# A change to a kernel

A Trainium2 kernel in raw Bass for eight cores. Each change is traced through the code before it is run; then its result is given, and at the end why.

## The inputs

From the reference program:

~~~python
D_MODEL = 1024
BATCH = 1
SEQ = 1024
DEPTH = 1
MIX_WIDTH = 2 * D_MODEL
HEAD_DIM = 128
GDN_HEADS = 6
MLSTM_HEADS = 6
MEM_HEADS = 4
GDN_W = GDN_HEADS * HEAD_DIM
MLSTM_W = MLSTM_HEADS * HEAD_DIM
MEM_W = MEM_HEADS * HEAD_DIM
N_MEM = 256
CONV_WIDTH = 4
CHUNK = 64
EPS = 1e-6
SPLITS = [GDN_W, GDN_W, GDN_W, GDN_HEADS, GDN_HEADS, GDN_W,
          MLSTM_W, MLSTM_W, MLSTM_W, MLSTM_HEADS, MLSTM_HEADS, MLSTM_W, MLSTM_W,
          MEM_W, MEM_W]
IN_COLS = 4 * GDN_W + 2 * GDN_HEADS + 5 * MLSTM_W + 2 * MLSTM_HEADS + 2 * MEM_W
kernel_name = 'hybrid_gdn_mlstm_memxattn_block'
_drawn_inputs = setup_inputs
def setup_inputs(seed: int = 0) -> dict:
    key = jax.random.key(seed)
    ks = jax.random.split(key, 16)
    f32 = jnp.float32
    nrm = jax.random.normal
    x = nrm(ks[0], (BATCH, SEQ, D_MODEL), f32)
    mem = nrm(ks[1], (BATCH, N_MEM, D_MODEL), f32)
    norm_g = 1.0 + 0.02 * nrm(ks[2], (DEPTH, D_MODEL), f32)
    w_in = nrm(ks[3], (DEPTH, D_MODEL, IN_COLS), f32) * D_MODEL ** -0.5
    conv_w = nrm(ks[4], (DEPTH, CONV_WIDTH, 3 * GDN_W), f32) * CONV_WIDTH ** -0.5
    gdn_a_log = jnp.log(jax.random.uniform(ks[5], (DEPTH, GDN_HEADS), f32, minval=1.0, maxval=16.0))
    dt = jnp.exp(jax.random.uniform(ks[6], (DEPTH, GDN_HEADS), f32,
                                    minval=math_log(1e-3), maxval=math_log(1e-1)))
    gdn_dt_bias = dt + jnp.log(-jnp.expm1(-dt))
    gdn_norm_g = 1.0 + 0.02 * nrm(ks[7], (DEPTH, HEAD_DIM), f32)
    mlstm_i_bias = 0.1 * nrm(ks[8], (DEPTH, MLSTM_HEADS), f32)
    mlstm_f_bias = jax.random.uniform(ks[9], (DEPTH, MLSTM_HEADS), f32, minval=3.0, maxval=6.0)
    mlstm_norm_g = 1.0 + 0.02 * nrm(ks[10], (DEPTH, MLSTM_HEADS, HEAD_DIM), f32)
    mem_norm_g = 1.0 + 0.02 * nrm(ks[11], (DEPTH, D_MODEL), f32)
    w_mem_kv = nrm(ks[12], (DEPTH, D_MODEL, 2 * MEM_W), f32) * D_MODEL ** -0.5
    w_out = nrm(ks[13], (DEPTH, MIX_WIDTH, D_MODEL), f32) * MIX_WIDTH ** -0.5
    final_norm_g = 1.0 + 0.02 * nrm(ks[14], (D_MODEL,), f32)
    return {'x': x, 'mem': mem, 'norm_g': norm_g, 'w_in': w_in, 'conv_w': conv_w,
            'gdn_a_log': gdn_a_log, 'gdn_dt_bias': gdn_dt_bias, 'gdn_norm_g': gdn_norm_g,
            'mlstm_i_bias': mlstm_i_bias, 'mlstm_f_bias': mlstm_f_bias, 'mlstm_norm_g': mlstm_norm_g,
            'mem_norm_g': mem_norm_g, 'w_mem_kv': w_mem_kv, 'w_out': w_out,
            'final_norm_g': final_norm_g}
def setup_inputs(seed=0):
    import zlib
    import numpy as np
    out = dict(_drawn_inputs(seed))
    spreads = {}
    factors = {'norm_g': 2.989,
     'gdn_a_log': 3.04,
     'gdn_norm_g': 136.571,
     'mlstm_i_bias': 64.0,
     'mlstm_norm_g': 149.86,
     'mem_norm_g': 36.602,
     'final_norm_g': 23.864}
    for name, (base, spread) in spreads.items():
        noise = np.random.default_rng([zlib.crc32(name.encode()), seed]).standard_normal(out[name].shape)
        drawn = base * np.exp(spread * noise) if base else spread * noise
        out[name] = __import__('jax').numpy.asarray(drawn.astype(out[name].dtype))
    for name, factor in factors.items():
        out[name] = (out[name] * factor).astype(out[name].dtype)
    return out
~~~

## The kernel

This version passes the check below. Parts that the changes do not touch are left out, as marked.

~~~python
from contextlib import ExitStack
import concourse.bass as bass
import numpy as np
from concourse import mybir
F32 = mybir.dt.float32
F32R = mybir.dt.float32r
ALU = mybir.AluOpType
ACT = mybir.ActivationFunctionType
AX = mybir.AxisListType
CORES = 8
P = 128
D_MODEL = 1024
SEQ = 1024
N_MEM = 256
MIX = 2 * D_MODEL
KT = D_MODEL // P
NC = SEQ // P
OWN = NC - 1
HALF = 512
GH, MH, XH = 6, 6, 4
GW, MW, XW = GH * P, MH * P, XH * P
EPS = 1e-6
SCALE = float(P) ** -0.5
# ... lines 24 to 28 left out
UNIT = KT * TERMS
P_GDN, P_MLSTM, PARAMS = 72, 73, 73 + MH
LEVELS = 7
BLOCK_LEVEL = 4
BLOCK = 1 << BLOCK_LEVEL
BLOCKS = P // BLOCK
ABOVE = LEVELS - BLOCK_LEVEL
WCOLS = 256
RING = 4
# ... lines 38 to 43 stand in the diff
QCOLS = PAST + P
GATES = 4 * GH
R_MI, R_MF, R_GA, R_GB = 0, 1, 2, 3
T_G, T_E, T_F, T_L, T_X, T_NE, NTAB = 0, 1, 2, 3, 4, 5, 6
O_GZ, O_MQ, O_XQ, O_MO, O_MZ, O_XZ, O_COLS = [int(v) for v in np.cumsum([0, GW, MW, XW, MW, MW, XW])]
KV, GATE, GK, GQ, MK, OWNP, WOUT = "kv", "gate", "gk", "gq", "mk", "own", "out"
def own_slots(first, width):
    return [(OWNP, c // WCOLS) for c in range(first, first + width, WCOLS)]
GZ, MQ, MO, MZ, XQ, XZ = (own_slots(c, w) for c, w in
                          ((O_GZ, GW), (O_MQ, MW), (O_MO, MW), (O_MZ, MW), (O_XQ, XW), (O_XZ, XW)))
BEFORE = [(GATE, 0), (GK, 0), (KV, 0), (KV, 1), (KV, 2), (KV, 3), XQ[0], XQ[1], (GQ, 0)]
# ... lines 55 to 62 left out
SLOTS = BEFORE + [s for p in PHASE for s in p]
# ... lines 64 to 71 left out
TICKS = {GATE: 2, KV: 1, GK: 2, GQ: 1, MK: 1, OWNP: 1}
# ... lines 73 to 76 left out
UNITS = FIRST_SIX + units_of([(s, k, n) for s, (k, n) in enumerate(SLOTS) if 2 <= s < FIRST_OUT])
# ... lines 78 to 82 left out
def split_after():
    ends = list(np.cumsum([TICKS[u[1]] * UNIT for u in UNITS]))
    units = {s: [i for i, u in enumerate(UNITS) if u[0] == s] for s in range(len(SLOTS))}
    out, last = {}, 0
# ... lines 87 to 93 stand in the diff
        out.setdefault(last, []).append(s)
    return out
def loaded(slot):
    return 16 * sum(LOADS[SLOTS[s][0]] for s in range(slot % RING, slot + 1, RING))
def unit_of(kind, n, part):
    return next(i for i, u in enumerate(UNITS) if u[1:] == (kind, n, part))
SPLITS = split_after()
QUARTERS = 4
# ... lines 102 to 117 left out
def ends_of(p):
    a, b = phase_units(p)
    ends, t = [], 0
# ... lines 121 to 124 left out
def plan(p):
    first, ends = phase_units(p)[0], ends_of(p)
# ... lines 127 to 138 left out
class Steps:
    def __init__(self, eng, sem):
        self.eng, self.sem, self.n = eng, sem, 0
    def done(self, ins):
        self.n += 1
        ins.then_inc(self.sem, 1)
        self.eng.wait_ge(self.sem, self.n)
def build(nc, x, live, away, mem, norm_g, w_in, conv_w, a_log, dt_bias, gdn_g, i_bias, f_bias, mlstm_g,
          mem_g, w_kv, w_out, final_g, out, cut, inverse):
    ctx = ExitStack()
    with ctx:
# ... lines 150 to 152 left out
        def sb(name, shape, dt=F32, offset=None):
            if offset is None:
                offset = place[0]
                place[0] += size_of(shape)
            return nc.alloc_sbuf_tensor_at(name, shape, dt, offset=offset)
        def sem(name):
            return ctx.enter_context(nc.semaphore(name))
        def over(ap, n):
            return ap.unsqueeze(2).broadcast_to([P, ap.shape[1], n])
        def each(ap, n):
            return ap.unsqueeze(1).broadcast_to([P, n, ap.shape[1]])
        ident = sb("ident", [P, P])
        upper = sb("upper", [P, P])
# ... lines 166 to 176 left out
        g_hi = sb("g_hi", [P, NC], F32R)
        g_lo = sb("g_lo", [P, NC])
# ... lines 179 to 199 left out
        ones = sb("ones", [P, P], offset=place[0])
# ... lines 201 to 227 left out
        early_end = place[0]
# ... lines 229 to 238 left out
        gu_his = [sb(f"gu_hi{i}", [P, NC, P], F32R, offset=at) for i, at in enumerate((fk_at, minv_at))]
        gu_lo = sb("gu_lo", [P, NC, P], F32R, offset=raw_at + 4 * LEAD)
        flat = lambda t: t[:, :, :].rearrange("p a b -> p (a b)")
        spot = [work_at]
        def early(name, shape, dt=F32):
            t = sb(name, shape, dt, offset=spot[0])
            spot[0] += size_of(shape)
            assert spot[0] <= early_end, name
# ... lines 247 to 249 left out
        x_tok = sb("x_tok", [P, 2, D_MODEL], offset=gdn_at)
        g_rows = sb("g_rows", [P, 2, D_MODEL], offset=ex_at)
        x_in = sb("x_in", [P, 3, D_MODEL], offset=minv_at)
# ... lines 253 to 259 stand in the diff
        gate_w = w_raw[:, 0, :, 0:GATES]
        spot = [mkq_at]
# ... lines 262 to 266 left out
        f_t = early("f_t", [P, NC, MH])
        i_t = early("i_t", [P, NC, MH])
# ... lines 269 to 271 left out
        probs_at = work_at + size_of(qraw.shape) + size_of(qt.shape) + 4 * (O_COLS - 2 * SEQ)
        probs = sb("probs", [P, XH, N_MEM], offset=probs_at)
        probs_t = sb("probs_t", [P, 2 * XH, P], offset=probs_at + 4 * SEQ)
        xqt = sb("xqt", [P, XH, P], offset=mkq_at)
        mx_hi = sb("mx_hi", [P, len(MIXED), P], F32R, offset=gdn_at)
        mx_lo = sb("mx_lo", [P, len(MIXED), P], F32R, offset=raw_at)
        x_own = sb("x_own", [P, D_MODEL], offset=ex_at)
        fg_row = sb("fg_row", [P, D_MODEL], offset=fk_at)
        y = sb("y", [P, D_MODEL], offset=minv_at + 4 * SEQ)
# ... lines 281 to 287 stand in the diff
            q_conv q_silu q_turned q_sq q_pair q_sse q_rq
            g_cut g_cut_out g_blocks g_binv g_binv_out g_back g_mt0 g_a g_x g_b g_m g_c g_mt g_ks g_r g_y g_z g_up g_s g_qs g_cq g_att g_o g_osq g_oms g_ors g_done
# ... lines 290 to 293 left out
        S = {n: sem(n) for n in names}
# ... lines 295 to 330 left out
        def out_part(i):
            bank, first = ((0, 0), (0, WCOLS), (1, 0), (7, 0))[i]
# ... lines 333 to 338 left out
        def _(sp):
            def load(s):
                kind, n = SLOTS[s]
                place = s % RING
                if s >= RING:
                    sp.wait_ge(S["unit_done"], last_unit(s - RING))
                if kind == GATE:
                    for first, col in ((G_A, R_GA * GH), (M_I, R_MI * GH)):
                        sp.dma_start(gate_w[:, :, col:col + 2 * GH], w_cols[:, :, first:first + 2 * GH])\
                            .then_inc(w_loaded[place], 16)
                    return
                if kind in (GK, MK):
                    for i, first in enumerate((G_K, G_V) if kind == GK else (M_K, M_V)):
                        sp.dma_start(w_raw[:, place, :, i * P:(i + 1) * P],
                                     w_cols[:, :, first + n * P:first + (n + 1) * P]).then_inc(w_loaded[place], 16)
                    return
                if kind == KV:
                    src = kv_cols[:, :, n * WCOLS:(n + 1) * WCOLS]
                elif kind == WOUT:
                    r, i = divmod(n, GROUPS)
                    heads = MIXED[r * KT:(r + 1) * KT]
                    cut = next(j for j in range(1, KT) if heads[j] != heads[j - 1] + 1)
                    for a, b in ((0, cut), (cut, KT)):
                        sp.dma_start(w_raw[:, place, a:b, :],
                                     wo_rows[:, heads[a]:heads[a] + b - a, i * WCOLS:(i + 1) * WCOLS])\
                            .then_inc(w_loaded[place], 16)
                    return
                else:
                    c = n * WCOLS
                    if kind == GQ:
                        first = G_Q + c
                    elif c < O_XQ:
                        first = G_Z + c
                    elif c < O_MO:
                        first = X_Q + c - O_XQ
                    elif c < O_XZ:
                        first = M_O + c - O_MO
                    else:
                        first = X_Z + c - O_XZ
                    src = w_cols[:, :, first:first + WCOLS]
                sp.dma_start(w_raw[:, place, :, :], src).then_inc(w_loaded[place], 16)
            def x_tile(i):
                src, t = TILES[i]
# ... lines 382 to 399 stand in the diff
                n = conv_w.shape[1] // P
                sp.dma_start(param_rows[r * n:(r + 1) * n, :], conv_w[r].rearrange("(b p) -> b p", p=P))\
                    .then_inc(S["params_loaded"], 16)
            assert taps == 72
            sp.dma_start(param_rows[taps:taps + 1, :], gdn_g.rearrange("(a p) -> a p", a=1)).then_inc(S["params_loaded"], 16)
            sp.dma_start(param_rows[taps + 1:taps + 1 + MH, :], mlstm_g).then_inc(S["params_loaded"], 16)
# ... lines 406 to 411 left out
            sp.dma_start(live_t[:, :], live).then_inc(S["window_loaded"], 16)
            sp.dma_start(away_t[:, :], away).then_inc(S["window_loaded"], 16)
# ... lines 414 to 420 left out
            def cut_out(h):
                sp.wait_ge(S["g_cut"], h + 1)
                sp.dma_start(by_tokens(cut), by_rows[:, :, :]).then_inc(S["g_cut_out"], 16)
                sp.wait_ge(S["g_cut_out"], 16 * (h + 1))
                if h:
                    sp.wait_ge(S["g_att"], h)
                sp.dma_start(b_pairs[:, :, :], cut).then_inc(S["g_blocks"], 16)
            loads(last_unit(1))
            cut_out(0)
            for h in range(GH):
                cum = plan(h)
                loads(cum["d1"][1] if h else last_unit(3))
                sp.wait_ge(S["g_binv"], h + 1)
                sp.dma_start(inverse, b_inv[:, :, :]).then_inc(S["g_binv_out"], 16)
                sp.wait_ge(S["g_binv_out"], 16 * (h + 1))
                sp.dma_start(by_rows[:, :, :], by_tokens(inverse)).then_inc(S["g_back"], 16)
# ... lines 437 to 440 left out
            sp.wait_ge(S["g_c"], (ABOVE + 1) * GH)
            sp.dma_start(x_own[:, :], x[OWN * P:SEQ, :]).then_inc(S["o_loaded"], 16)
            sp.dma_start(fg_row[:, :], final_g.partition_broadcast(P)).then_inc(S["o_loaded"], 16)
            for s in range(FIRST_OUT + RING, len(SLOTS)):
                load(s)
            for i in range(2):
                cols = slice(i * HALF, (i + 1) * HALF)
                sp.wait_ge(S["o_out"], i + 1)
                sp.dma_start(out[:, cols], y[:, cols]).then_inc(S["o_st"], 16)
            sp.wait_ge(S["o_st"], 32)
        @block.gpsimd
        def _(pool):
# ... lines 453 to 488 left out
            for i in range(NC + 2):
# ... lines 490 to 498 left out
                if i in range(3, 3 + ABOVE):
                    level_masks(BLOCK_LEVEL + i - 3)
            def decays_lo(h):
                pool.wait_ge(S["g_tab"], h + 1)
                if h:
# ... lines 504 to 513 stand in the diff
                pool.wait_ge(S["g_sse"], h + 1)
                pool.tensor_tensor(sm[:, 1, :], sm[:, 0, :], minus_half[:, 0:NC], ALU.pow).then_inc(S["g_rk"], 1)
            def finish(h):
# ... lines 517 to 521 left out
            def gdn(h):
# ... lines 523 to 528 left out
                if h + 1 < GH:
                    decays_hi(h + 1)
                pool.wait_ge(S["q_sse"], h + 1)
                pool.tensor_tensor(sm[:, 9, 0:1], sm[:, 8, 0:1], minus_half[:, 0:1], ALU.pow).then_inc(S["q_rq"], 1)
                if h + 1 < GH:
                    key_norms(h + 1)
# ... lines 535 to 541 stand in the diff
            finish(GH - 1)
            pool.wait_ge(S["o_ms"], 1)
            pool.tensor_tensor(sm[:, 28, 0:1], sm[:, 27, 0:1], minus_half[:, 0:1], ALU.pow).then_inc(S["o_rs"], 1)
        @block.scalar
        def _(act):
            chain = Steps(act, S["act_chain"])
            def square(i):
                act.wait_ge(S[f"x_loaded{i % 3}"], 16 * (i // 3 + 1))
                if i:
                    act.wait_ge(S["x_square"], i)
                act.activation(raw[:, 1, LEAD:], x_in[:, i % 3, :], ACT.Square,
                               accum_out=ss_tiles[:, i:i + 1]).then_inc(S["x_square"], 1)
# ... lines 554 to 560 left out
            def split_hi(s):
                act.wait_ge(w_loaded[s % RING], loaded(s))
                cols = slice(0, GATES if SLOTS[s][0] == GATE else WCOLS)
                act.activation(w_hi[:, s % RING, :, cols], w_raw[:, s % RING, :, cols], ACT.Copy).then_inc(w_hi_done, 1)
            def unit_copy(i):
                s, kind, n, part = UNITS[i]
                bank = i % 2
                act.wait_ge(S["unit_done"], i + 1)
                if kind == GATE:
                    act.wait_ge(S["gate_bias"], 1)
# ... lines 571 to 577 stand in the diff
                elif kind == GK:
                    b, half = divmod(part, 2)
                    if n:
# ... lines 581 to 584 left out
                    act.activation(raw[:, b, LEAD + half * HALF:LEAD + (half + 1) * HALF], ps[:, bank, :], ACT.Copy)\
                        .then_inc(S["unit_out"], 1)
                elif kind == GQ:
                    if n:
                        act.wait_ge(S["q_conv"], 2 * n)
                    act.activation(qraw[:, part, :], ps[:, bank, WCOLS - QCOLS:WCOLS], ACT.Copy).then_inc(S["unit_out"], 1)
# ... lines 591 to 595 left out
                elif part < OWN:
# ... lines 597 to 600 left out
                    act.activation(vx[:, part % 2, 0:P], ps[:, bank, P:2 * P], ACT.Copy).then_inc(S["unit_out"], 1)
                else:
# ... lines 603 to 608 left out
                    act.activation(mstate[:, :], ps[:, 7, 0:P + 1], ACT.Copy).then_inc(S["m_state"], 1)
# ... lines 610 to 612 left out
            def advance(upto):
                while st[0] < upto:
                    unit_copy(st[0])
                    st[0] += 1
            act.wait_ge(S["g_sent"], 1)
            act.activation(g_rows[:, 1, :], ps[:, 2:4, :].rearrange("p a b -> p (a b)"), ACT.Copy).then_inc(S["g_kept"], 1)
            square(0)
            square(1)
            for i in range(NC):
# ... lines 622 to 633 stand in the diff
            advance(3)
            def first_tap(h, b):
                act.wait_ge(S["unit_out"], unit_of(GK, h, 2 * b + 1) + 1)
                act.activation(flat((kcs, vcs)[b][h % 2]), raw[:, b, FIRST:FIRST + SEQ], ACT.Copy,
                               scale=params[:, GH * (b + 1) + h:GH * (b + 1) + h + 1]).then_inc(S["g_tap"], 1)
            def conv_gate(h, b):
                act.wait_ge(S["g_conv"], 2 * h + b + 1)
                act.activation(flat((kcs, vcs)[b][h % 2]), flat((kcs, vcs)[b][h % 2]), ACT.Silu).then_inc(S["g_silu"], 1)
            def decay_exp(h):
                for half in range(2):
                    act.wait_ge(S["g_decay"], 2 * h + half + 1)
                    act.activation(ex[:, 4 * half:4 * half + 4, :],
                                   ps[:, 4 + half, :].rearrange("p (c t) -> p c t", c=4), ACT.Exp).then_inc(S["g_exp"], 1)
            def keys(h):
                for half in range(2):
                    act.wait_ge(S["g_kt"], 2 * h + half + 1)
                    act.activation(fks[h % 2][:, 4 * half:4 * half + 4, :],
                                   ps[:, key_bank(h) + half, :].rearrange("p (c t) -> p c t", c=4), ACT.Copy).then_inc(S["g_fk"], 1)
                for c in range(NC):
                    act.wait_ge(S["g_fk"], 2 * h + c // 4 + 1)
                    act.activation(raw[:, 0, LEAD + c * P:LEAD + (c + 1) * P], fks[h % 2][:, c, :], ACT.Square,
                                   accum_out=sm[:, 0, c:c + 1]).then_inc(S["g_sq"], 1)
            def turned_rows(dst):
                act.activation(dst, ps[0:MH, 2:4, :].rearrange("p a b -> p (a b)"), ACT.Copy).then_inc(S["gate_kept"], 1)
            turned_gates = ps[:, 2, 0:NC * GATES].rearrange("p (c g r) -> p c g r", c=NC, g=4)
            act.wait_ge(S["gate_turned"], 1)
            chain.done(act.activation(e_t[:, :, :, :], turned_gates[:, :, R_MF:R_GA + 1, :], ACT.Abs))
            act.activation(e_t[:, :, :, :], e_t[:, :, :, :], ACT.Exp, scale=-1.0).then_inc(S["gate_act"], 1)
# ... lines 662 to 693 stand in the diff
                           ps[:, 3, 0:3 * 48].rearrange("p (k h c) -> p k h c", k=3, h=MH), ACT.Exp)\
                .then_inc(S["gate_exp"], 1)
            advance(before(8)[1])
            act.wait_ge(S["x_qt"], 1)
            act.activation(flat(xqt), ps[:, 2, :], ACT.Copy).then_inc(S["x_qc"], 1)
            advance(before(len(BEFORE))[1])
            act.wait_ge(S["x_sc"], 2)
            act.wait_ge(S["x_nb"], 1)
            for h in range(XH):
                act.activation(probs[:, h, :], ps[:, 2 + h // 2, (h % 2) * N_MEM:(h % 2 + 1) * N_MEM], ACT.Exp,
                               scale=SCALE, bias=sm[:, 30, h:h + 1], accum_out=sm[:, 31, h:h + 1]).then_inc(S["x_p"], 1)
# ... lines 705 to 709 left out
            def m_first(h):
                act.wait_ge(S["m_turned"], h + 1)
                act.activation(flat(mkq), ps[:, m_bank(h), 0:2 * P], ACT.Copy).then_inc(S["m_kq"], 1)
# ... lines 713 to 731 left out
            def turned_hi(q):
                act.wait_ge(S["t_turned"], q + 1)
                for first, n, gain in gained(q):
                    ins = act.activation(mx_hi[:, first:first + n, :], turned(q, first, n), ACT.Copy,
                                         scale=1.0 if gain is None else params[:, gain:gain + 1])
                ins.then_inc(S["t_hi"], 1)
            def gdn(h):
# ... lines 739 to 754 left out
                act.wait_ge(S["g_c"], (ABOVE + 1) * h + 1)
                for half in range(2):
                    act.activation(minv_t[:, 4 * half:4 * half + 4, :],
                                   ps[:, 4 + half, :].rearrange("p (c t) -> p c t", c=4), ACT.Copy).then_inc(S["g_mt0"], 1)
# ... lines 759 to 795 left out
                act.activation(og[:, :], ps[:, 4, 0:P], ACT.Copy, scale=tab[:, h, T_E, OWN:NC]).then_inc(S["g_cq"], 1)
                act.wait_ge(S["g_o"], h + 1)
                act.wait_ge(S["q_sq"], h + 1)
                if h == GH - 1:
                    act.wait_ge(S["m_hsq"], MH)
# ... lines 801 to 813 left out
        def _(dve):
            chain = Steps(dve, S["dve_chain"])
            quarters = [0]
            def lo_quarters(upto, most=QUARTERS * len(SLOTS)):
                upto = min(upto, quarters[0] + most)
                while quarters[0] < upto:
                    s, q = divmod(quarters[0], QUARTERS)
                    dve.wait_ge(w_hi_done, s + 1)
                    at = (slice(0, P), s % RING, slice(q * KT // QUARTERS, (q + 1) * KT // QUARTERS),
                          slice(0, GATES if SLOTS[s][0] == GATE else WCOLS))
                    ins = dve.tensor_tensor(w_lo[at], w_raw[at], w_hi[at].bitcast(F32), ALU.subtract)
                    if q == QUARTERS - 1:
                        ins.then_inc(w_split, 1)
                    quarters[0] += 1
            def split_lo(s):
                lo_quarters(QUARTERS * (s + 1))
# ... lines 830 to 832 left out
            def scale(i):
                if i >= 2:
                    dve.wait_ge(S["x_turned"], 2 * (i - 1))
                dve.wait_ge(S["x_rstd"], i + 1)
                dve.scalar_tensor_tensor(out=x_tok[:, i % 2, :], in0=x_in[:, i % 3, :],
                                         scalar=rstd_tiles[:, i:i + 1], in1=g_rows[:, 1 if i < NC else 0, :],
                                         op0=ALU.mult, op1=ALU.mult).then_inc(S["x_scaled"], 1)
            def low(i):
                hi, lo = (xn_hi, xn_lo) if i < NC else (mem_hi, mem_lo)
                cols = slice(i % NC * P, (i % NC + 1) * P)
                for q in range(2):
                    dve.wait_ge(S["x_hi"], 2 * i + q + 1)
                    dve.tensor_tensor(lo[:, 4 * q:4 * q + 4, cols],
# ... lines 846 to 869 stand in the diff
                if tap == 1:
                    dve.wait_ge(S["g_tap"], 2 * h + b + 1)
# ... lines 872 to 875 left out
                ins = dve.scalar_tensor_tensor(out=dst, in0=raw[:, b, FIRST + tap:FIRST + tap + SEQ],
                                               scalar=params[:, col:col + 1], in1=dst, op0=ALU.mult, op1=ALU.add)
                if tap < 3:
                    ins.then_inc(S["dve_chain"], 1)
                    chain.n += 1
                    taken[b] = chain.n
                else:
                    ins.then_inc(S["g_conv"], 1)
            def log_decays(h):
                chain.done(dve.tensor_copy(g_hi[:, :], tab[:, h, T_G, :]))
                dve.tensor_tensor(g_lo[:, :], tab[:, h, T_G, :], g_hi[:, :].bitcast(F32), ALU.subtract).then_inc(S["g_tab"], 1)
            gates = ps[:, 2, 0:NC * GATES].rearrange("p (c g r) -> p c g r", c=NC, g=4)
            dve.wait_ge(S["gate_act"], 1)
            dve.tensor_scalar(u_t[:, :, :, :], e_t[:, :, :, :], 1.0, None, ALU.add).then_inc(S["gate_u"], 1)
            dve.wait_ge(S["gate_u"], 1)
            chain.done(dve.scalar_tensor_tensor(out=e_t[:, :, :, :], in0=u_t[:, :, :, :], scalar=1.0, in1=e_t[:, :, :, :],
                                                op0=ALU.subtract, op1=ALU.subtract))
            dve.wait_ge(S["gate_act"], 2)
            chain.done(dve.tensor_scalar(eb_t[:, :, :], eb_t[:, :, :], 1.0, None, ALU.add))
            dve.reciprocal(tab[:, 0:GH, T_X, :].rearrange("p h c -> p c h"), eb_t[:, :, :])
            dve.wait_ge(S["gate_act"], 3)
# ... lines 897 to 900 left out
            chain.done(dve.scalar_tensor_tensor(out=tab[:, 0:GH, T_G, :].rearrange("p h c -> p c h"), in0=sp_t[:, :, 1, :],
                                                scalar=-1.0, in1=each(a_exp[:, :], NC), op0=ALU.mult, op1=ALU.mult))
            log_decays(0)
            dve.wait_ge(S["window_loaded"], 32)
            dve.scalar_tensor_tensor(out=f_t[:, :, :], in0=sp_t[:, :, 0, :], scalar=-1.0, in1=over(live_t[:, :], MH),
                                     op0=ALU.mult, op1=ALU.mult)
            chain.done(dve.tensor_tensor(i_t[:, :, :], gates[:, :, R_MI, :], over(live_t[:, :], MH), ALU.mult))
            dve.tensor_tensor(i_t[:, :, :], i_t[:, :, :], over(away_t[:, :], MH), ALU.add).then_inc(S["gate_in"], 1)
# ... lines 909 to 925 stand in the diff
                    .then_inc(S["gate_diff"], 1)
                chain.done(dve.tensor_tensor(f_t[:, :, :], f_t[:, :, :], m_past, ALU.add))
                dve.tensor_tensor(tab[:, GH:, T_G, :].rearrange("p h c -> p c h"), f_t[:, :, :], m_now, ALU.subtract)\
                    .then_inc(S["gate_tab"], 1)
# ... lines 930 to 951 left out
            def key_squares(h):
# ... lines 953 to 955 left out
                dve.tensor_tensor(pair_qs[h % 2][:, :], ex[:, OWN, :], upper[:, :], ALU.mult).then_inc(S["g_exu"], 1)
# ... lines 957 to 964 left out
            def pairs(h, half):
                dve.wait_ge(S["g_kk"], 2 * h + half + 1)
                for c in range(4 * half, 4 * half + 4):
                    ins = dve.scalar_tensor_tensor(out=ex[:, c, :], in0=ps[:, 4 + half, (c % 4) * P:(c % 4 + 1) * P],
                                                   scalar=sm[:, weight_row(h), c:c + 1], in1=ex[:, c, :],
                                                   op0=ALU.mult, op1=ALU.mult)
                ins.then_inc(S["g_pair"], 1)
            def cut_blocks(h):
                dve.wait_ge(S["g_pair"], 2 * h + 2)
                if h:
                    dve.wait_ge(S["g_m"], ABOVE * (h - 1) + 1)
# ... lines 976 to 986 left out
            def m_start(h):
                dve.tensor_scalar(mdm[:, :], upper[:, :], tab[:, GH + h, T_G, OWN:NC], None, ALU.mult).then_inc(S["m_gu"], 1)
# ... lines 989 to 1015 left out
            def turned_lo(q):
                dve.wait_ge(S["t_hi"], q + 1)
                for first, n, gain in gained(q):
                    hi = mx_hi[:, first:first + n, :].bitcast(F32)
                    if gain is None:
                        ins = dve.tensor_tensor(mx_lo[:, first:first + n, :], turned(q, first, n), hi, ALU.subtract)
                    else:
                        ins = dve.scalar_tensor_tensor(out=mx_lo[:, first:first + n, :], in0=turned(q, first, n),
                                                       scalar=params[:, gain:gain + 1], in1=hi, op0=ALU.mult,
                                                       op1=ALU.subtract)
                ins.then_inc(S["t_lo"], 1)
# ... lines 1027 to 1037 left out
            def query(h):
# ... lines 1039 to 1043 left out
                for tap in range(1, 4):
                    col = 18 * tap + h
                    ins = dve.scalar_tensor_tensor(out=qt[:, i, :], in0=qraw[:, i, tap:tap + P], scalar=params[:, col:col + 1],
# ... lines 1047 to 1049 left out
                ins.then_inc(S["q_conv"], 1)
            def new_values(h):
                for half in range(2):
                    c4 = slice(4 * half, 4 * half + 4)
                    dve.wait_ge(S["g_vt"], 2 * h + half + 1)
                    dve.tensor_tensor(vcs[h % 2][:, c4, :], ps[:, 4 + half, :].rearrange("p (c t) -> p c t", c=4),
                                      over(sm[:, 4, c4], P), ALU.mult).then_inc(S["g_nv"], 1)
            def inverted(h):
                chain.done(dve.tensor_copy(b_inv[:, :, :], block_ident[:, :, :]))
                dve.wait_ge(S["g_blocks"], 16 * (h + 1))
                for k in range(BLOCK - 1):
                    below = BLOCK - 1 - k
                    row = b_inv[:, k, 0:k + 1].unsqueeze(1).broadcast_to([NC * BLOCKS, below, k + 1])
# ... lines 1063 to 1067 left out
                    ins = dve.tensor_tensor(target, target, step, ALU.add)
                    if k < BLOCK - 2:
                        chain.done(ins)
                ins.then_inc(S["g_binv"], 1)
# ... lines 1072 to 1082 left out
            def masked_back(h):
                dve.wait_ge(S["g_back"], 16 * (h + 1))
                dve.tensor_tensor(minvs[h % 2][:, :, :].rearrange("p c (g j) -> p c g j", g=BLOCKS),
                                  by_rows[:, :, :].unsqueeze(2).broadcast_to([P, NC, BLOCKS, BLOCK]),
                                  block_mask[:, :, :].unsqueeze(1).broadcast_to([P, NC, BLOCKS, BLOCK]), ALU.mult)\
# ... lines 1088 to 1100 stand in the diff
                    split_lo(9)
                    x_divided()
                    next_keys(0)
# ... lines 1104 to 1164 left out
            def gdn(h):
# ... lines 1166 to 1170 left out
                for l in range(BLOCK_LEVEL, LEVELS):
                    b, n = 1 << l, l - BLOCK_LEVEL
                    spare(cum, f"t{l - 1}" if n else "d2", f"b{l}", 4 if n == 0 else 2)
                    dve.wait_ge(S["g_a"], ABOVE * h + n + 1)
# ... lines 1175 to 1178 left out
                    if n:
                        dve.wait_ge(S["g_c"], (ABOVE + 1) * h + n + 1)
# ... lines 1181 to 1195 left out
                for c in range(NC):
# ... lines 1197 to 1206 left out
                    if c < OWN:
                        dve.wait_ge(S["g_up"], 7 * h + c + 1)
                        if c == 0:
                            ins = dve.tensor_copy(state[:, :], ps[:, 6, 0:P])
                        else:
                            ins = dve.scalar_tensor_tensor(out=state[:, :], in0=state[:, :], scalar=tab[:, h, T_L, c:c + 1],
                                                           in1=ps[:, 6, 0:P], op0=ALU.mult, op1=ALU.add)
                        ins.then_inc(S["g_s"], 1)
# ... lines 1215 to 1249 left out
        def _(pe):
# ... lines 1251 to 1262 left out
            def feed(i):
                _, _, n, part = UNITS[i]
# ... lines 1265 to 1267 left out
                pe.matmul(ps[:, 7, 0:P + 1], kend[:, part % 2, :], vx[:, part % 2, :], start=(part == 0),
                          stop=(part == OWN - 1)).then_inc(S["m_fed"], 1)
            st = {"unit": 0, "product": 0, "ticks": 0, "out": 0}
            def project(upto):
                while st["ticks"] < upto:
                    i, j = st["unit"], st["product"]
                    s, kind, n, part = UNITS[i]
                    bank = i % 2
                    if j == 0:
                        if part == 0:
                            pe.wait_ge(w_split, s + 1)
                        if kind in (GATE, GK) and n == 0:
# ... lines 1280 to 1287 stand in the diff
                        mm = by_dims(ps[0:GATES, bank, :], *weights(s, 0, GATES), *tokens(part * HALF, HALF), j)
                    elif kind == KV and n < 2:
                        mm = by_dims(ps[:, bank, 0:N_MEM], *weights(s, part * P, P), mem_hi, mem_lo, j)
                    elif kind == KV:
                        cols = slice(part * P, (part + 1) * P)
                        mm = by_tokens(ps[:, bank, 0:WCOLS], *weights(s), mem_hi[:, :, cols], mem_lo[:, :, cols], j)
                    elif kind == GK:
                        b, half = divmod(part, 2)
                        mm = by_dims(ps[:, bank, :], *weights(s, b * P, P), *tokens(half * HALF, HALF), j)
                    elif kind == GQ:
                        mm = by_dims(ps[:, bank, 0:WCOLS], *weights(s, part * P, P), *tokens(SEQ - WCOLS, WCOLS), j)
                    else:
                        t = part if kind == MK else OWN
                        mm = by_tokens(ps[:, bank, 0:WCOLS], *weights(s), *tokens(t * P, P), j)
                    st["ticks"] += TICKS[kind]
                    st["product"] += 1
                    if j == UNIT - 1:
                        mm.then_inc(S["unit_done"], 1)
                        st["unit"], st["product"] = i + 1, 0
                        if kind == MK and part:
                            feed(i - 1)
            def turn_tile(i):
                if i >= 2:
                    pe.wait_ge(S["x_lo"], 2 * (i - 1))
                pe.wait_ge(S["x_scaled"], i + 1)
                for q in range(2):
                    for k in range(4):
                        mm = pe.transpose(ps[:, 4 + 2 * (i % 2) + q, k * P:(k + 1) * P],
                                          x_tok[:, i % 2, (4 * q + k) * P:(4 * q + k + 1) * P], ident[:, :])
                    mm.then_inc(S["x_turned"], 1)
            def rows_of(src):
                for c in range(NC):
                    mm = pe.transpose(ps[0:MH, 2 + c // 4, (c % 4) * P:(c % 4 + 1) * P], src[:, c, :], ident[:, :])
                mm.then_inc(S["gate_rows"], 1)
            def table_sums(first):
                for i, lhs in enumerate((upper, later, ones)):
                    mm = pe.matmul(ps[:, 3, i * 48:(i + 1) * 48], lhs[:, :], tab[:, first:first + GH, T_G, :],
# ... lines 1325 to 1337 stand in the diff
            turn_tile(6)
# ... lines 1339 to 1361 stand in the diff
                                       g[:, 4 * half:4 * half + 4, :].rearrange("p c t -> p (c t)"),
                                       start=(part == 0), stop=(part == 1))
                    mm.then_inc(S["g_decay"], 1)
            def keys(h):
                pe.wait_ge(S["g_silu"], 2 * h + 1)
                pe.wait_ge(S["g_exp"], 2 * h + 2)
                for half in range(2):
                    for c in range(4 * half, 4 * half + 4):
                        mm = pe.transpose(ps[:, key_bank(h) + half, (c % 4) * P:(c % 4 + 1) * P], kcs[h % 2][:, c, :],
                                          ident[:, :])
                    mm.then_inc(S["g_kt"], 1)
            def key_pairs(h):
                kc = kcs[h % 2]
                for half in range(2):
                    pe.wait_ge(S["g_fk"], 2 * h + half + 1)
                    for c in range(4 * half, 4 * half + 4):
                        mm = pe.matmul(ps[:, 4 + half, (c % 4) * P:(c % 4 + 1) * P], kc[:, c, :], kc[:, c, :],
                                       start=(c % 4 == 0), stop=(c % 4 == 3), skip_group_check=True)
                    mm.then_inc(S["g_kk"], 1)
            def values(h):
# ... lines 1382 to 1384 left out
                for half in range(2):
                    pe.wait_ge(S["g_pair"], 2 * h + half + 1)
                    for c in range(4 * half, 4 * half + 4):
# ... lines 1388 to 1404 stand in the diff
                for c in range(NC):
# ... lines 1406 to 1414 stand in the diff
            pe.wait_ge(S["unit_out"], before(8)[1])
            pe.wait_ge(S["gate_exp"], 2)
# ... lines 1417 to 1419 left out
            project(before(8)[0] + 28)
# ... lines 1421 to 1428 left out
            def m_turn(h):
# ... lines 1430 to 1434 left out
                bank = m_bank(h)
                pe.matmul(ps[:, bank, 2 * P:3 * P], later_r[:, :].bitcast(F32), mdm[:, :], start=True, stop=True)
                pe.transpose(ps[:, bank, 0:P], mkown[:, :], ident[:, :])
                pe.transpose(ps[:, bank, P:2 * P], own_of(O_MQ, h), ident[:, :]).then_inc(S["m_turned"], 1)
# ... lines 1439 to 1619 left out
def kernel(**inputs):
# ... lines 1621 to 1627 left out
    for core in range(CORES):
        before = SEQ - (core + 1) * P
        window = np.zeros_like(x)
        window[before:] = x[:SEQ - before]
        row = np.arange(SEQ)
# ... lines 1633 to 1641 left out
~~~

## The check

Each version is built for the chip and then run in the instruction-level simulator with its race detector on. The run must end, and the outputs must be finite and agree with the reference within bounds. A version can fail by a data race, a semaphore race, a deadlock, NaN or inf, wrong values, a read of memory that it has not written, or a refusal by the build. The simulator fills memory that was never written with NaN and refuses most reads of bytes that still belong to an earlier tile.

## Change 1, to the kernel above

~~~diff
--- before.py
+++ after.py
@@ -38,6 +38,7 @@
 DECAYS, TURN, PRODUCTS = 0, 2, 4
 LOAD_TICKS = 45
 SPLIT_TICKS = 70
+HEAD_SPLIT_TICKS = 120
 PAST = 3
 LEAD = 8
 FIRST = LEAD - PAST
@@ -87,7 +88,7 @@
     for s in range(RING, FIRST_OUT + RING - 1):
         final = (units[s] or [len(UNITS)])[0] - 1
         came = ends[units[s - RING][-1]] + LOAD_TICKS if units[s - RING] else 0
-        needed = ends[final] - SPLIT_TICKS
+        needed = ends[final] - (HEAD_SPLIT_TICKS if s < len(BEFORE) else SPLIT_TICKS)
         fit = [i for i in range(last, final + 1) if ends[i] >= came]
         early = [i for i in fit if ends[i] <= needed]
         last = early[-1] if early else fit[0] if fit else final
@@ -253,7 +254,7 @@
         norm_in = sb("norm_in", [1, D_MODEL], offset=raw_at + 4 * LEAD)
         mem_in = sb("mem_in", [1, D_MODEL], offset=early_end + 4 * SEQ)
         gz = sb("gz", [GATES, SEQ], offset=early_end + 4 * SEQ)
-        f_rows = sb("f_rows", [MH, SEQ], offset=early_end)
+        f_rows = sb("f_rows", [MH, SEQ], offset=early_end + 4 * SEQ)
         m_rows = sb("m_rows", [MH, SEQ + 8], offset=minv_at + 4 * SEQ)
         gu_lo_0 = sb("gu_lo_0", [P, NC, P], F32R, offset=minv_at)
         masked_0 = sb("masked_0", [P, NC, P], offset=minv_at)
@@ -281,7 +282,7 @@
         y_sq = own[:, 0:D_MODEL]
         ps = nc.alloc_psum_tensor("ps", [P, 8, HALF], F32)
         names = """consts tiny x_loaded0 x_loaded1 x_loaded2 x_square x_rstd x_scaled x_turned x_hi
-            x_lo params_loaded grows g_sent g_kept window_loaded gate_bias gate_act gate_u gate_turned gate_tab gate_sum
+            x_lo params_loaded grows grows_mem g_sent g_gu_first g_kept window_loaded gate_bias gate_act gate_u gate_turned gate_tab gate_sum
             gate_exp gate_in gate_rows gate_kept gate_m gate_back gate_diff gate_m_tab gate_ea params_turned params_out tables
             unit_done unit_out
             g_tab g_gu g_decay g_exp g_exu g_tap g_conv g_silu g_kt g_fk g_sq g_sse g_rk g_w g_kk g_pair g_vt g_nv
@@ -382,18 +383,18 @@
                 if i >= 3:
                     sp.wait_ge(S["x_scaled"], i - 2)
                 sp.dma_start(x_in[:, i % 3, :], src[t * P:(t + 1) * P, :]).then_inc(S[f"x_loaded{i % 3}"], 16)
-            for g, at in ((norm_g, norm_in), (mem_g, mem_in)):
-                sp.dma_start(at[:, :], g.rearrange("(a d) -> a d", a=1)).then_inc(S["grows"], 16)
+            for g, at, row in ((norm_g, norm_in, "grows"), (mem_g, mem_in, "grows_mem")):
+                sp.dma_start(at[:, :], g.rearrange("(a d) -> a d", a=1)).then_inc(S[row], 16)
             x_tile(0)
             x_tile(1)
             x_tile(2)
             load(0)
+            load(1)
             x_tile(3)
             for src, group, col in ((dt_bias, R_GA, 1), (i_bias, R_MI, 1), (f_bias, R_MF, 1)):
                 sp.dma_start(gcol[group * GH:(group + 1) * GH, col:col + 1], src.rearrange("(h a) -> h a", a=1))\
                     .then_inc(S["tiny"], 16)
             sp.dma_start(a_exp[:, :], a_log.partition_broadcast(P)).then_inc(S["tiny"], 16)
-            load(1)
             x_tile(4)
             taps = conv_w.shape[0] * conv_w.shape[1] // P
             for r in range(conv_w.shape[0]):
@@ -504,10 +505,10 @@
                     pool.wait_ge(S["g_conv"], 2 * h + 1)
                 else:
                     pool.wait_ge(S["x_scaled"], NC + 2)
-                pool.tensor_tensor((gu_lo if h else gu_lo_0)[:, :, :], each(upper[:, :], NC), over(g_lo[:, :], P), ALU.mult)
+                pool.tensor_tensor((gu_lo if h else gu_lo_0)[:, :, :], each(upper[:, :], NC), over(g_lo[:, :], P), ALU.mult)\
+                    .then_inc(S["g_gu"], 1)
             def decays_hi(h):
-                if h:
-                    pool.wait_ge(S["g_c"], (ABOVE + 1) * h - 1)
+                pool.wait_ge(S["g_c"], (ABOVE + 1) * h - 1)
                 pool.tensor_tensor(gu_his[h % 2][:, :, :], each(upper[:, :], NC), over(g_hi[:, :].bitcast(F32), P), ALU.mult)\
                     .then_inc(S["g_gu"], 1)
             def key_norms(h):
@@ -535,7 +536,6 @@
                 else:
                     mlstm(h)
             decays_lo(0)
-            decays_hi(0)
             key_norms(0)
             for h in range(GH):
                 gdn(h)
@@ -571,7 +571,7 @@
                     act.activation(gz[:, part * HALF:(part + 1) * HALF], ps[0:GATES, bank, :], ACT.Identity,
                                    bias=gcol[0:GATES, 1:2], scale=gcol[0:GATES, 0:1]).then_inc(S["unit_out"], 1)
                 elif kind == KV:
-                    if n == 0 and part == 0:
+                    if n == 2 and part == 0:
                         act.wait_ge(S["gate_m"], 1)
                     dst = memk[:, 2 * n + part, :] if n < 2 else memv[:, part, (n - 2) * WCOLS:(n - 1) * WCOLS]
                     act.activation(dst, ps[:, bank, 0:N_MEM], ACT.Copy).then_inc(S["unit_out"], 1)
@@ -622,12 +622,15 @@
                 if i + 2 < NC + 1:
                     square(i + 2)
                 high(i)
-                if i < 2:
-                    split_hi(i)
+                if i == 2:
+                    split_hi(0)
+                if i == 4:
+                    split_hi(1)
                 if i == 6:
                     advance(1)
+            square(NC + 1)
             advance(2)
-            square(NC + 1)
+            split_hi(2)
             act.wait_ge(S["tiny"], 64)
             act.activation(a_exp[:, :], a_exp[:, :], ACT.Exp).then_inc(S["gate_ea"], 1)
             high(NC)
@@ -662,32 +665,36 @@
             act.activation(eb_t[:, :, :], turned_gates[:, :, R_GB, :], ACT.Exp, scale=-1.0).then_inc(S["gate_act"], 1)
             act.wait_ge(S["gate_u"], 1)
             act.activation(l_t[:, :, :, :], u_t[:, :, :, :], ACT.Ln).then_inc(S["gate_act"], 1)
+            act.wait_ge(S["g_tab"], 1)
+            for c in range(NC):
+                ins = act.activation(gu_his[0][:, c, :], upper[:, :], ACT.Copy, scale=g_hi[:, c:c + 1].bitcast(F32))
+            ins.then_inc(S["g_gu_first"], 1)
             high(NC + 1)
             advance(4)
             act.wait_ge(S["params_out"], 1)
             first_tap(0, 0)
-            split_hi(2)
+            split_hi(3)
+            decay_exp(0)
             act.wait_ge(S["gate_sum"], 1)
             act.activation(tab[:, 0:GH, T_E:T_L + 1, :].rearrange("p h k c -> p k h c"),
                            ps[:, 3, 0:3 * 48].rearrange("p (k h c) -> p k h c", k=3, h=GH), ACT.Exp)\
                 .then_inc(S["gate_exp"], 1)
-            act.wait_ge(S["gate_rows"], 1)
-            turned_rows(f_rows[:, :])
             advance(5)
             conv_gate(0, 0)
-            decay_exp(0)
             keys(0)
             advance(6)
             first_tap(0, 1)
+            act.wait_ge(S["gate_rows"], 1)
+            turned_rows(f_rows[:, :])
+            advance(7)
             act.wait_ge(S["gate_rows"], 2)
             turned_rows(m_rows[:, 1:SEQ + 1])
-            split_hi(3)
             advance(8)
+            conv_gate(0, 1)
             act.wait_ge(S["gate_diff"], 1)
             act.activation(tab[:, GH:, T_X, :], tab[:, GH:, T_X, :], ACT.Exp).then_inc(S["gate_m_tab"], 1)
             act.wait_ge(S["gate_tab"], 1)
             act.activation(guard[:, :], ps[:, 2, OWN * MH:NC * MH], ACT.Exp, scale=-1.0).then_inc(S["gate_exp"], 1)
-            conv_gate(0, 1)
             advance(10)
             act.wait_ge(S["gate_sum"], 2)
             act.activation(tab[:, GH:, T_E:T_L + 1, :].rearrange("p h k c -> p k h c"),
@@ -846,24 +853,26 @@
                                       ps[:, 4 + 2 * (i % 2) + q, :].rearrange("p (k t) -> p k t", k=4),
                                       hi[:, 4 * q:4 * q + 4, cols].bitcast(F32), ALU.subtract)\
                         .then_inc(S["x_lo"], 1)
-            dve.wait_ge(S["g_sent"], 2)
-            dve.tensor_copy(g_rows[:, 0, :], ps[:, 0:2, :].rearrange("p a b -> p (a b)")).then_inc(S["g_kept"], 1)
-            dve.wait_ge(S["g_kept"], 2)
+            dve.wait_ge(S["g_kept"], 1)
             scale(0)
             for i in range(NC):
                 scale(i + 1)
                 low(i)
                 if i == 1:
-                    split_lo(0)
-                if 2 <= i < 2 + QUARTERS:
-                    lo_quarters(QUARTERS + i - 1)
-                if i == 3:
                     dve.wait_ge(S["tiny"], 64)
                     dve.tensor_tensor(gcol[0:GATES, 1:2], gcol[0:GATES, 1:2], gcol[0:GATES, 0:1], ALU.mult)\
                         .then_inc(S["gate_bias"], 1)
-            scale(NC + 1)
+                if i == 3:
+                    split_lo(0)
+                if i == 4:
+                    dve.wait_ge(S["g_sent"], 2)
+                    dve.tensor_copy(g_rows[:, 0, :], ps[:, 2:4, :].rearrange("p a b -> p (a b)")).then_inc(S["g_kept"], 1)
+                if 4 <= i:
+                    lo_quarters(QUARTERS + i - 3)
             dve.wait_ge(S["params_turned"], 1)
             dve.tensor_copy(params[:, 0:PARAMS], ps[:, 3, 0:PARAMS]).then_inc(S["params_out"], 1)
+            scale(NC + 1)
+            split_lo(2)
             low(NC)
             taken = {}
             def conv_tap(h, b, tap):
@@ -909,17 +918,18 @@
             low(NC + 1)
             for tap in range(1, 4):
                 conv_tap(0, 0, tap)
-            split_lo(2)
+            split_lo(3)
             dve.memset(m_rows[:, 0:1], 0.0)
             def after_cut():
                 dve.wait_ge(S["gate_exp"], 1)
                 dve.tensor_scalar(tab[:, 0:GH, T_NE, :], tab[:, 0:GH, T_E, :], -1.0, None, ALU.mult)
+                split_lo(4)
                 for tap in range(1, 4):
                     conv_tap(0, 1, tap)
                 dve.wait_ge(S["gate_kept"], 2)
                 dve.tensor_tensor_scan(m_rows[:, 1:SEQ + 1], f_rows[:, :], m_rows[:, 1:SEQ + 1], 0.0, ALU.add, ALU.max)\
                     .then_inc(S["gate_m"], 1)
-                split_lo(3)
+                split_lo(5)
                 dve.wait_ge(S["gate_back"], 1)
                 m_now, m_past = (ps[:, 2, a:a + 48].rearrange("p (c r) -> p c r", c=NC) for a in (0, 48))
                 dve.tensor_tensor(tab[:, GH:, T_X, :].rearrange("p h c -> p c h"), i_t[:, :, :], m_now, ALU.subtract)\
@@ -1088,13 +1098,13 @@
                     .then_inc(S["g_m"], 1)
             def blocks(h, cum):
                 if h == 0:
+                    split_lo(6)
                     new_values(0)
-                    split_lo(4)
                     inverted(0)
-                    split_lo(5)
+                    split_lo(7)
                     m_tables()
+                    split_lo(8)
                     masked_back(0)
-                    split_lo(8)
                     x_most()
                     query(0)
                     query(1)
@@ -1280,8 +1290,6 @@
                             pe.wait_ge(S["x_lo"], NC * (part % 2 + 1))
                         if kind == KV and n == 0 and part == 0:
                             pe.wait_ge(S["x_lo"], 2 * (NC + 2))
-                        if i == 0:
-                            pe.wait_ge(S["g_kept"], 2)
                         if i >= 2:
                             pe.wait_ge(S["unit_out"], i - 1)
                     if kind == GATE:
@@ -1325,13 +1333,18 @@
                                    start=(i == 0), stop=(i == 2), skip_group_check=True)
                 mm.then_inc(S["gate_sum"], 1)
             pe.wait_ge(S["consts"], 1)
-            pe.wait_ge(S["grows"], 32)
-            for bank, at in ((2, norm_in), (0, mem_in)):
+            def broadcast(at):
                 for q in range(2):
-                    mm = pe.matmul(ps[:, bank + q, :], ones[0:1, :], at[:, q * HALF:(q + 1) * HALF], start=True, stop=True)
+                    mm = pe.matmul(ps[:, 2 + q, :], ones[0:1, :], at[:, q * HALF:(q + 1) * HALF], start=True, stop=True)
                 mm.then_inc(S["g_sent"], 1)
-            for i in range(5):
+            pe.wait_ge(S["grows"], 16)
+            broadcast(norm_in)
+            for i in range(4):
                 turn_tile(i)
+            pe.wait_ge(S["grows_mem"], 16)
+            pe.wait_ge(S["g_kept"], 1)
+            broadcast(mem_in)
+            turn_tile(4)
             project(20)
             turn_tile(5)
             project(40)
@@ -1339,23 +1352,26 @@
             project(60)
             turn_tile(7)
             pe.wait_ge(S["params_loaded"], 96)
+            pe.wait_ge(S["g_kept"], 2)
             pe.transpose(ps[:, 3, 0:PARAMS], param_rows[0:PARAMS, :], ident[0:PARAMS, 0:PARAMS]).then_inc(S["params_turned"], 1)
             project(112)
             turn_tile(8)
-            project(156)
+            project(152)
             pe.wait_ge(S["unit_out"], 3)
             for c in range(NC):
                 mm = pe.transpose(ps[:, 2, c * GATES:(c + 1) * GATES], gz[:, c * P:(c + 1) * P], ident[0:GATES, 0:GATES])
             mm.then_inc(S["gate_turned"], 1)
-            project(164)
+            project(160)
             turn_tile(9)
-            project(204)
+            project(200)
             pe.wait_ge(S["g_tab"], 1)
             pe.wait_ge(S["params_out"], 1)
             table_sums(0)
-            project(240)
+            project(220)
             def decays(h):
-                pe.wait_ge(S["g_gu"], h + 1)
+                pe.wait_ge(S["g_gu"], 2 * h + 1)
+                if h == 0:
+                    pe.wait_ge(S["g_gu_first"], 1)
                 for half in range(2):
                     for part, g in enumerate((gu_his[h % 2], gu_lo if h else gu_lo_0)):
                         mm = pe.matmul(ps[:, 4 + half, :], later_r[:, :],
@@ -1388,17 +1404,18 @@
                         mm = pe.transpose(ps[:, 4 + half, (c % 4) * P:(c % 4 + 1) * P], vcs[h % 2][:, c, :], ident[:, :])
                     mm.then_inc(S["g_vt"], 1)
             decays(0)
+            project(264)
+            pe.wait_ge(S["x_lo"], 2 * (NC + 2))
+            keys(0)
+            project(282)
+            key_pairs(0)
             pe.wait_ge(S["gate_exp"], 1)
             pe.wait_ge(S["gate_in"], 1)
             rows_of(f_t)
-            project(268)
-            pe.wait_ge(S["x_lo"], 2 * (NC + 2))
-            keys(0)
-            project(288)
-            key_pairs(0)
+            project(320)
             pe.wait_ge(S["gate_kept"], 1)
             rows_of(i_t)
-            project(350)
+            project(390)
             pe.wait_ge(S["gate_m"], 1)
             pe.wait_ge(S["gate_kept"], 2)
             for i, first in enumerate((1, 0)):
@@ -1406,9 +1423,9 @@
                     at = i * NC * MH + c * MH
                     mm = pe.transpose(ps[:, 2, at:at + MH], m_rows[:, first + c * P:first + (c + 1) * P], ident[0:MH, 0:MH])
             mm.then_inc(S["gate_back"], 1)
-            project(376)
+            project(400)
             values(0)
-            project(396)
+            project(420)
             pe.wait_ge(S["gate_tab"], 1)
             table_sums(GH)
             project(before(8)[0] + 14)
~~~

### Trace

1. The diff, hunk by hunk.
- Constants and `split_after`: slots 4 to 8 get `needed` 120 ticks before the final unit instead of 70, so the ACT `split_hi` positions move.
- `f_rows` moves to `early_end + 4 * SEQ`, the offset of `gz` and `mem_in`.
- Semaphores `grows_mem` and `g_gu_first` are new.
- SP: `mem_in` signals `grows_mem`; `load(1)` moves before `x_tile(3)`.
- Pool: `decays_lo` increments `g_gu`; `decays_hi(0)` goes away.
- ACT: the `gate_m` wait moves from KV n=0 to n=2; `split_hi` 0 to 3 move; ACT writes `gu_his[0]`; gate rows and exps are reordered.
- DVE: the mem row copy moves to i=4 and reads banks 2 and 3; `gcol` moves to i=1; `split_lo(0)` to i=3; the slot 1 quarters to i=4..7; later `split_lo` calls move.
- PE: the bank 0/1 guard goes; `broadcast` uses banks 2 and 3 twice; `project` counts, `decays` waits and the order of `rows_of` change.

2. Broadcast rows. PE sends `norm_in` to banks 2 and 3 (`g_sent` 1). ACT copies them after `g_sent` 1 and raises `g_kept` to 1. PE waits `grows_mem` 16 and `g_kept` 1, then overwrites the banks and raises `g_sent` to 2. DVE copies after `g_sent` 2, giving `g_kept` 2, and PE waits for 2 before the parameter transpose into bank 3. Only ACT can make the first `g_kept` increment, since DVE's follows `g_sent` 2. Banks 0 and 1 are no longer used here, so the removed `i == 0` wait is not missed.

3. Does `scale(8)` read `g_rows[:, 0]` without a wait on DVE's own copy? The copy is at i=4. `scale(6)` at i=5 follows it and raises `x_scaled` to 7; `turn_tile(6)` waits for 7 and brings `x_turned` to 14; `scale(8)` waits `x_turned` 2*(8-1)=14. The Trainium skill's VectorE page says that a same-engine read-after-write needs a semaphore or one intervening op. Here there are several ops in between and a round trip through PE. Closed.

4. `f_rows` on the bytes of `gz` and `mem_in`. PE reads `mem_in` before unit 0; ACT writes `gz` after `unit_done` 1. PE reads `gz` before `gate_turned`, and ACT waits for that before it writes `f_rows`. The moved `gate_m` wait fits `memv` lying there, but its placement is left out.

5. `g_gu`. Head 0 gives one increment (lo). Each later head gives lo and hi, so head 1 ends at 3 = 2*1+1. For head 0 the ACT writes `gu_his[0]` after `g_tab` 1, and PE waits `g_gu_first` 1. The ACT scale is a [P,1] slice of `g_hi` bitcast to F32, which is a legal operand.

6. The size of a unit decides where PE meets its waits. TERMS is left out, but the passing code does `project(156)` and then waits `unit_out` 3, so three first units at 2*8*TERMS ticks each must be complete: 48*TERMS is at most 156, and TERMS is at most 3. Unit 0 therefore ends at tick 48 at the latest (UNIT=24, two ticks per product).

Which unit is unit 1? `FIRST_SIX` is left out. In the passing code unit 1 starts inside `project(60)`, before `turn_tile(7)`. A unit with odd `part` would wait `x_lo` 16, which needs tile 7, so it cannot be GATE part 1. Starting slot 1 with GK part 2 would skip its split wait, because that wait is made only at `part == 0`. Unit 1 is thus GK part 0, slot 1. That agrees with `advance(4)` before `first_tap(0, 0)`.

7. The slot 1 low split, by hand. Old: `2 <= i < 6` with `lo_quarters(QUARTERS + i - 1)`: i=2 gives 5 and i=5 gives 8. So quarter index 7, which carries `then_inc(w_split, 1)`, was issued after `low(5)`. New: `lo_quarters(QUARTERS + i - 3)`: i=4 gives 5, i=5 gives 6, i=6 gives 7, i=7 gives 8. The second `w_split` increment now comes at i=7, after `scale(8)` and `low(7)` in the loop body.

8. Does PE need that increment before it makes tile 7? The PE order is `turn_tile(4)`, `project(20)`, `turn_tile(5)`, `project(40)`, `turn_tile(6)`, `project(60)`, `turn_tile(7)`.
- `project(20)`: unit 0 waits `w_split` 1, which is `split_lo(0)` at i=3, and `x_lo` 8 from `low(0..3)`. Of the turned tiles both need only 0 to 3, with `split_hi(0)` at ACT i=2. It proceeds.
- `project(40)`: still unit 0.
- `project(60)`: ticks reach 48 and the loop continues since 48 < 60. It enters i=1, j=0, part 0 and executes `pe.wait_ge(w_split, s + 1)` with s=1, a wait for 2.

On DVE at i=7, `scale(8)` waits `x_turned` 14, which `turn_tile(6)` supplied. `low(7)` then waits `x_hi` 2*7+0+1 = 15. Each tile gives two `x_hi` increments, so the fifteenth belongs to ACT's `high(7)`. That copies the transposes of tile 7, the same PSUM which `low(7)` subtracts from, and they are written by `turn_tile(7)`. PE has not issued `turn_tile(7)`: it stands behind the wait for `w_split` 2.

9. Can the cycle be broken elsewhere? `w_split` is incremented only in `lo_quarters`. After i=6 the call has reached upto=7, so quarters 4 to 6 are done and quarter 7 is not. The next DVE call is behind `low(7)`. ACT can pass i=6, because unit 0 is done at tick 48 and `advance(1)` closes; it then stands at `high(7)`. PE executes its stream in order, and the pull-ahead of LDWEIGHTS described for TensorE in the Trainium skill does not carry a MATMUL or transpose past a queued wait. The cycle is PE (`w_split` 2) on DVE (`x_hi` 15) on ACT (tile 7's transposes) on PE.

10. Remaining places, briefly. For `split_after`, with ends 48, 96, 144, 192, 240, 288, 312, slot 4 has came 189 and needed 384-120=264, so its split falls after unit 4 instead of unit 6, in order after `split_hi(3)`. The removed `if h` in `decays_hi` is matched by calls only with h+1 of at least 1. Neither affects the stop in step 8, which comes earlier.

11. The only fault followed to a failure is the cycle of step 8. It rests on program order and counts, so it holds on every schedule and is met in the first normalisation loop, before gates or outputs exist. The forecast is a deadlock: PE stops at `w_split` 2, DVE in `low(7)`, ACT at tile 7.

Verdict before the run: it deadlocks (chance of passing: 4 in 100).

### Result

The version deadlocked.

~~~text
DeadlockException: Deadlock detected!
simulate(): machine quiescent with 13 timeline(s) still parked — deadlock:
  Core 0: ACT waits for PE, PE waits for DVE, DVE waits for ACT.
  Core 0: ACT is stuck at I-580 (Activation, kernel.py:558): x_turned (Sem108) is 14 and must be >= 15. PE I-3498 (Matmult, kernel.py:1323) would add 1, but comes 11 instructions after I-3486, where PE is stuck; 5 more instructions would add to it.
  Core 0: PE is stuck at I-3486 (EventSemaphore, just before kernel.py:1263): w_split (Sem236) is 1 and must be >= 2. DVE I-1570 (TensorTensor, kernel.py:831) would add 1, but comes 2 instructions after I-1566, where DVE is stuck; 42 more instructions would add to it.
  Core 0: DVE is stuck at I-1566 (Tens
~~~

## Trying a fix

Step 8's cycle: PE at I-3486 wants w_split 2, DVE waits in `low(7)`, ACT wants x_turned 15. Quarter 7 must precede `low(7)`; steps of two at i=4 and i=5 supply it. The same slip: `project(390)` enters unit 10 at tick 384 and wants unit_out 9 before gate_back.

~~~diff
--- before.py
+++ after.py
@@ -868,6 +868,6 @@
                     dve.wait_ge(S["g_sent"], 2)
                     dve.tensor_copy(g_rows[:, 0, :], ps[:, 2:4, :].rearrange("p a b -> p (a b)")).then_inc(S["g_kept"], 1)
-                if 4 <= i:
-                    lo_quarters(QUARTERS + i - 3)
+                if 4 <= i < 6:
+                    lo_quarters(QUARTERS + 2 * (i - 3))
             dve.wait_ge(S["params_turned"], 1)
             dve.tensor_copy(params[:, 0:PARAMS], ps[:, 3, 0:PARAMS]).then_inc(S["params_out"], 1)
@@ -1416,5 +1416,5 @@
             pe.wait_ge(S["gate_kept"], 1)
             rows_of(i_t)
-            project(390)
+            project(384)
             pe.wait_ge(S["gate_m"], 1)
             pe.wait_ge(S["gate_kept"], 2)
~~~

`w_split` reaches 2 after `low(5)`, with `split_hi(1)` already issued at i=4. Stopping at 384 finishes unit 9 only, so `gate_back` can release DVE's `gate_diff` and then `advance(10)`, which `project(400)` needs. The tick sum assumes a likely UNIT of 24. Remaining risks are left-out waits on the recounted `g_gu`, and a hidden race over the bytes of `gu_his[0]` or the moved `f_rows`; they leave moderate confidence. Chance of passing: 66 in 100.

The patched version passed the check.

The patched version passed, so the printed cycle is gone; it was not run on a chip. Neither hunk was run alone, and the stop at `project(390)` was never reached in a run, so its reading still rests on the left-out unit order. The patch adds no wait. It gives up part of the change's spacing: slot 1's quarters come two a trip at i=4 and i=5, and `project(390)` shrinks to 384. Another place to mend is `project(60)`, which could stop at 48.

## Why change 1 failed

Each engine meets its waits in program order, so a wait inside `project` also holds back every transpose written after that call. The rule comes from the code. Before the change `QUARTERS + i - 1` reached 8 at i=5, which kept `project(60)` safe, and `project(350)` stood before the `gate_back` transposes and ended inside unit 8.

The second place follows the same rule, in the likely unit order. After `advance(8)` ACT waits for `gate_diff` before `advance(10)`, and DVE gives `gate_diff` only after `gate_back`. Units 8 and 9 may therefore be multiplied before `gate_back`, but unit 10 may not be entered.

A chip would hang too: the Trainium skill's hang page lists unsatisfiable semaphore waits as a cause.

The trace in hindsight. Steps 7 to 9 decided it. The message prints `w_split` at 1 against 2 and `x_turned` at 14 against 15; it is cut off before the count that DVE waits for, so `x_hi` 15 comes from the code.

Step 10's 264 and its move from unit 6 to unit 4 rest on the left-out order of the units, and they hold in the likely one. Slot 4 is `(KV, 2)`, and `final` is the unit before its first, so the last of slot 3, which ends at 384. The last end at or below 264 is unit 4's, 240; the old 384-70=314 gives unit 6, which ends at 312. What the step misses is the likely second stop at `project(390)`, which this run never reached.

Step 6 rests on left-out `TERMS` and `FIRST_SIX` and bounds unit 0 only from above, yet step 8 takes "still unit 0" at tick 40. The stop after `turn_tile(6)` settles that. Step 4's placement doubt stays open.

To carry over. When a split on one engine is moved to a later loop trip, or a count of products before a signal is raised, check that no wait met on the way needs work which another engine does only after something the waiting engine issues later.
